# A change to a kernel

A Trainium2 kernel in Tile for eight cores. Each change is traced through the code before it is run; then its result is given, and at the end why.

## The inputs

From the reference program:

~~~python
D_MODEL = 1024
BATCH = 1
SEQ = 128
DEPTH = 1
DEC_BATCH = 1
DEC_SEQ = 1024
PAST_LEN = 128
GRID_W = 64
POS_BASE = 10000.0
D_SSD = 1024
SSD_HEAD_DIM = 64
SSD_HEADS = D_SSD // SSD_HEAD_DIM
SSD_GROUPS = 2
SSD_HPG = SSD_HEADS // SSD_GROUPS
SSD_STATE = 128
SSD_CONV = 3
SSD_CHUNK = 128
SSD_CONV_DIM = D_SSD + 2 * SSD_GROUPS * SSD_STATE
D_SGU = 1024
SGU_GROUPS = 8
SGU_GROUP_DIM = D_SGU // SGU_GROUPS
SGU_CHUNK = 128
D_FF = 4 * D_MODEL
D_IN_PROJ = D_SSD + SSD_CONV_DIM + 2 * SSD_HEADS + 2 * D_SGU + 2 * D_MODEL
DN_ALPHA = (2.0 * DEPTH) ** 0.25
DN_BETA = (8.0 * DEPTH) ** -0.25
EPS = 1e-5
kernel_name = 'hybrid_ssd_sgu_diffusion_step'
~~~

The reference program's inputs, by name, type and shape, before any split over the cores:

~~~text
x_prompt: bfloat16 [1, 128, 1024]
x_sample: bfloat16 [1, 1024, 1024]
state_ssd_fwd: bfloat16 [1, 1, 16, 64, 128]
state_ssd_bwd: bfloat16 [1, 1, 16, 64, 128]
c: bfloat16 [1, 1024]
c_ctx: bfloat16 [1024]
w_ada: bfloat16 [1, 1024, 6144]
b_ada: bfloat16 [1, 6144]
w_in: bfloat16 [1, 1024, 6688]
conv_w: bfloat16 [1, 3, 1536]
conv_b: bfloat16 [1, 1536]
dt_bias_fwd: bfloat16 [1, 16]
dt_bias_bwd: bfloat16 [1, 16]
a_log_fwd: bfloat16 [1, 16]
a_log_bwd: bfloat16 [1, 16]
d_skip: bfloat16 [1, 16]
ssd_norm_w: bfloat16 [1, 1024]
sgu_ln_g: bfloat16 [1, 1024]
sgu_ln_b: bfloat16 [1, 1024]
w_spatial: bfloat16 [1, 8, 128, 128]
b_spatial: bfloat16 [1, 8, 128]
w_proj_a: bfloat16 [1, 1024, 1024]
w_proj_b: bfloat16 [1, 1024, 1024]
w_out: bfloat16 [1, 1024, 1024]
ln1_g: bfloat16 [1, 1024]
ln1_b: bfloat16 [1, 1024]
w_ff1: bfloat16 [1, 1024, 4096]
w_ff2: bfloat16 [1, 4096, 1024]
ln2_g: bfloat16 [1, 1024]
ln2_b: bfloat16 [1, 1024]
~~~

## The kernel

This version passes the check below. Parts that the changes do not touch are left out, as marked.

~~~python
import numpy as np
import ml_dtypes
import concourse.bass as bass
from concourse import mybir
BF = mybir.dt.bfloat16
F32 = mybir.dt.float32
AF = mybir.ActivationFunctionType
ALU = mybir.AluOpType
AX = mybir.AxisListType
GRP = [list(range(8))]
ds = bass.ds
ALPHA = float(2.0 ** 0.25)
EPS = 1e-5
T = 1152
NT = 144
HT = 72
SO = 1
PO = 1027
TW = 1156
def input_shard_spec():
    return {}
def _consts():
# ... lines 23 to 43 left out
def kernel(tc, ins, outs):
# ... lines 45 to 49 left out
    pid = nc.partition_id()
    from contextlib import ExitStack
    def mm(out, lhsT, rhs, start, stop, **kw):
        return pe.matmul(out, lhsT, rhs, start=start, stop=stop, **kw)
    def bc(ap, shape):
        return ap.to_broadcast(shape)
    win = ins["w_in"][0].rearrange("(k p) n -> p k n", p=128)
    wada = ins["w_ada"][0].rearrange("(k p) n -> p k n", p=128)
    SYNC = mybir.DependencyInfo(mybir.DependencyClass.Sync, mybir.DependencyReason.DATA)
    st = ExitStack()
    with st:
        P = st.enter_context(tc.tile_pool(name="P", bufs=1))
        PS = st.enter_context(tc.tile_pool(name="PS", bufs=8, space=bass.MemoryType.PSUM))
        W = st.enter_context(tc.tile_pool(name="W", bufs=4))
        X = st.enter_context(tc.tile_pool(name="X", bufs=1))
        cnt = [0]
        def sm(shape=(128, 512), dt=F32):
            cnt[0] += 1
            return PS.tile(list(shape), dt, name="sm%d" % cnt[0], tag="sm")
        def pt(name, shape, dt=BF, pool_=None, tag=None):
            return (pool_ or P).tile(list(shape), dt, name=name, tag=tag or name)
        mall1 = pt("mall1", [128, 8, 4], F32)
        mall2 = pt("mall2", [128, 8, 8], F32)
        strecv = pt("strecv", [128, 8, 18], F32)
# ... lines 74 to 76 left out
        gsend = pt("gsend", [128, 8, 288])
        gr = pt("gr", [128, 8, 288])
# ... lines 79 to 88 left out
        sems = list(cc.sems)
        def gather(i, out, in_, pat="R p f -> S p R f"):
            inc = cc.remote_dma_broadcast_einops(out, in_, remote_sem=sems[i], repeat=pat)
            cc.wait_inc(sems[i], inc, acquire=[out])
        def a2a(i, out, in_):
            inc = cc.remote_dma_broadcast_einops(out, in_, remote_sem=sems[i], rearrange="R p S f -> S p R f")
            cc.wait_inc(sems[i], inc, acquire=[out])
        A = tc.tile_pool(name="A", bufs=1)
        a = A.__enter__()
        queue = []
        def bulk(out, in_):
            d = sp.dma_start(out=out, in_=in_)
            if len(queue) >= 3:
                tc.add_manual_dep(d.ins, queue[-3].ins.name, SYNC, reason="few loads in flight")
            queue.append(d)
        man = ExitStack()
        ET = mybir.EngineType
# ... lines 106 to 109 left out
        act.dma_start(out=crow[0:8, :], in_=ins["c_ctx"].rearrange("(k p) -> k p", p=128))
        act.dma_start(out=crow[8:16, :], in_=ins["c"][0].rearrange("(k p) -> k p", p=128))
        ada = W.tile([128, 8, 1024], BF, name="ada", tag="w")
        bulk(ada[:, :, 0:256], wada[:, :, ds(pid * 256, 256)])
        pos = pt("pos", [80, 2048], BF, a, tag="Hb")
        bulk(pos[:], pos_d[:])
        bada = pt("bada", [1, 768], BF)
        pool.dma_start(out=bada[:, 0:256], in_=ins["b_ada"][:, ds(pid * 256, 256)])
        xraw = pt("xraw", [128, 9, 1024], BF, X, tag="S4")
        xsv = ins["x_sample"][0].rearrange("(c p) f -> p c f", p=128)
# ... lines 120 to 122 left out
        wblk = {}
        offs = {"x": pid * 128 + 1024, "u": pid * 128 + 2592, "z": pid * 128, "ga": pid * 128 + 4640, "gb": pid * 128 + 5664}
        def ldblk(n):
            wblk[n] = pt("w_" + n, [128, 8, 128], BF, a)
            bulk(wblk[n][:], win[:, :, ds(offs[n], 128)])
# ... lines 128 to 140 left out
        def wload(t, src):
            for i in range(4):
                bulk(t[:, 2 * i : 2 * i + 2, :], src[:, 2 * i : 2 * i + 2, :])
            return t
        wi = [0]
        def wslot(src):
            wi[0] += 1
            return wload(W.tile([128, 8, 1024], BF, name="wsl%d" % wi[0], tag="w"), src)
# ... lines 149 to 156 left out
        w_f1.append(wload(X.tile([128, 8, 1024], BF, name="wf11", tag="S4"), f1c(1)))
        ident = cs[:, 0:128]
        U, L, S = cs[:, 128:256], cs[:, 256:384], cs[0:108, 384:420]
        U32 = pt("U32", [128, 128], F32)
        L32 = pt("L32", [128, 128], F32)
        O32 = pt("O32", [128, 128], F32)
        oD = pt("oD", [128, 128], BF)
        ones1 = pt("ones1", [1, 128], BF)
        warm = a.tile([128, 512], BF, name="warm", tag="yt", bufs=2)
        dve.memset(warm[:], 0.0)
        dve.memset(ones1[:], 1.0)
        dve.memset(O32[:], 1.0)
        dve.memset(oD[:], 1.0 / 1024)
        hT = pt("hT", [128, 8, TW], BF, X, tag="S5")
        xT = hT
        pool.memset(hT[:, :, 0:1], 0.0)
        pool.memset(hT[:, :, 1025:1027], 0.0)
        pool.memset(hT[:, :, 1155:1156], 0.0)
        def warmup(n):
            ps = sm()
            for i in range(n):
                mm(ps[:], warm[:, 0:128], warm[:], True, True)
        warmup(6)
        psc = sm((128, 16))
        mm(psc[:], crow[:], ident[0:16, 0:16], True, True)
        sc = pt("sc", [128, 2, 8], BF)
        act.activation(out=sc[:].rearrange("p a k -> p (a k)"), in_=psc[:], func=AF.Silu)
        warmup(4)
        def modcols(i, c0, nb, all_):
            ps = sm((128, 16))
            for b in range(nb):
                o = c0 + 128 * b
                mm(ps[:, 2 * b : 2 * b + 2], bada[:, o : o + 128], ones1[:, 0:2], True, False)
                for k in range(8):
                    mm(ps[:, 2 * b : 2 * b + 2], ada[:, k, o : o + 128], sc[:, :, k], False, k == 7)
            col = pt("mcol%d" % i, [128, 2 * nb], F32)
            dve.tensor_copy(out=col[:], in_=ps[:, 0 : 2 * nb])
            gather(i, all_[:], col[:])
            return all_[:].rearrange("p r (b t) -> p (r b) t", t=2)
        mod1 = modcols(0, 0, 2, mall1)
        R = pt("R", [21, 128], BF)
        pool.dma_start(out=R[0:3, :], in_=ins["conv_w"][0][:, ds(pid * 128, 128)])
        pool.dma_start(out=R[15:16, :], in_=ins["conv_b"][:, ds(pid * 128, 128)])
        for t in range(3):
            pool.dma_start(out=R[3 + 4 * t : 7 + 4 * t, :], in_=ins["conv_w"][0][t, 1024:1536].rearrange("(q p) -> q p", p=128))
        pool.dma_start(out=R[16:20, :], in_=ins["conv_b"][0, 1024:1536].rearrange("(q p) -> q p", p=128))
        pool.dma_start(out=R[20:21, :], in_=ins["sgu_ln_g"][:, ds(pid * 128, 128)])
        dtb = pt("dtb", [128, 4], BF)
        alg = pt("alg", [128, 4], BF)
        for i, n in enumerate(["fwd", "bwd"]):
            pool.dma_start(out=dtb[:, 2 * i : 2 * i + 2], in_=bc(ins["dt_bias_" + n][:, ds(pid * 2, 2)], [128, 2]))
            pool.dma_start(out=alg[:, 2 * i : 2 * i + 2], in_=bc(ins["a_log_" + n][:, ds(pid * 2, 2)], [128, 2]))
        dsk = pt("dsk", [128, 1], BF)
        for h in range(2):
            pool.dma_start(out=dsk[64 * h : 64 * h + 64, :], in_=bc(ins["d_skip"][:, ds(pid * 2 + h, 1)], [64, 1]))
        pool.dma_start(out=bada[:, 256:768], in_=ins["b_ada"][:, ds(2048 + pid * 512, 512)])
        for g in range(2):
            b = sm()
            for k in range(4):
                mm(b[:, 128 * k : 128 * k + 128], xraw[:, 8, 512 * g + 128 * k : 512 * g + 128 * k + 128], ident, True, True)
            act.copy(out=xT[:, 4 * g : 4 * g + 4, PO : PO + 128], in_=b[:].rearrange("p (k t) -> p k t", k=4))
        for h in range(2):
            for k in range(8):
                b = sm()
                mm(b[:], pos[:, 128 * k : 128 * k + 128], pos[:, 1024 + 512 * h : 1536 + 512 * h], True, False, skip_group_check=True)
                for c in range(4):
                    mm(b[:, 128 * c : 128 * c + 128], xraw[:, 4 * h + c, 128 * k : 128 * k + 128], ident, False, c == 3, skip_group_check=True)
                o = SO + 512 * h
                if k % 2:
                    dve.tensor_copy(out=xT[:, k, o : o + 512], in_=b[:])
                else:
                    act.copy(out=xT[:, k, o : o + 512], in_=b[:])
        xa = pt("xa", [128, 8, NT], BF)
        xah = xa[:].rearrange("p k (a x) -> p k a x", a=2)
        pool.tensor_scalar(out=xah[:, :, :, 0:64], in0=xT[:, :, ds(pid * 128 + SO, 128)].rearrange("p k (a x) -> p k a x", a=2), scalar1=ALPHA, scalar2=1.0, op0=ALU.mult, op1=ALU.mult)
        pool.tensor_scalar(out=xah[:, :, :, 64:72], in0=xT[:, :, ds(pid * 16 + PO, 16)].rearrange("p k (a x) -> p k a x", a=2), scalar1=ALPHA, scalar2=1.0, op0=ALU.mult, op1=ALU.mult)
        sc1 = pt("sc1", [128, 8, 2], F32)
        dve.tensor_scalar(out=sc1[:], in0=mod1[:, 8:16, :], scalar1=1.0, scalar2=None, op0=ALU.add)
        for k in range(8):
            dve.tensor_scalar(out=hT[:, k, SO : SO + 1024], in0=xT[:, k, SO : SO + 1024], scalar1=sc1[:, k, 1:2], scalar2=mod1[:, k, 1:2], op0=ALU.mult, op1=ALU.add)
            act.activation(out=hT[:, k, PO : PO + 128], in_=xT[:, k, PO : PO + 128], func=AF.Identity, scale=sc1[:, k, 0:1], bias=mod1[:, k, 0:1])
        hown = pt("hown", [128, 8, 148], BF, a)
        dve.tensor_copy(out=hown[:, :, 0:130], in_=hT[:, :, ds(pid * 128, 130)])
        dve.tensor_copy(out=hown[:, :, 130:148], in_=hT[:, :, ds(pid * 16 + PO - 1, 18)])
        dve.tensor_copy(out=U32[:], in_=U)
        dve.tensor_copy(out=L32[:], in_=L)
        PIECES = ((0, 512, SO), (512, 512, SO + 512), (1024, 128, PO))
        def block(w):
            bs = [sm() for _ in range(3)]
            for k in range(8):
                for b, (t0, n, o) in zip(bs, PIECES):
                    mm(b[:, 0:n], w[:, k, :], hT[:, k, o : o + n], k == 0, k == 7)
            return bs
        def piece(w, i):
            t0, n, o = PIECES[i]
            b = sm()
            for k in range(8):
                mm(b[:, 0:n], w[:, k, :], hT[:, k, o : o + n], k == 0, k == 7)
            return b
        bx = block(wblk["x"])
        psb = []
        for half in range(2):
            ps = sm()
            for i in range(2):
                q = 2 * half + i
                for k in range(8):
                    mm(ps[:, 148 * i : 148 * i + 148], (ada[:, k, 768 + 128 * q : 896 + 128 * q] if q < 2 else wC[:, k, 128 * q - 256 : 128 * q - 128]), hown[:, k, :], k == 0, k == 7)
            psb.append(ps)
        psR = sm((128, 64))
        mm(psR[:, 0:21], R[:], ident[0:21, 0:21], True, True)
        pc = pt("pc", [128, 64], F32)
        dve.tensor_copy(out=pc[:, 0:21], in_=psR[:, 0:21])
        cw = lambda b, t: pc[:, (t if b == 0 else 2 + 4 * t + b) : (t if b == 0 else 2 + 4 * t + b) + 1]
        cb = lambda b: pc[:, 15 + b : 16 + b]
        sgg = pc[:, 20:21]
        cv = pt("cv", [128, T], F32, a)
        xc = pt("xc", [128, T], BF, a)
        for b, (t0, n, o) in zip(bx, PIECES):
            act.activation(out=cv[:, t0 : t0 + n], in_=b[:, 0:n], func=AF.Identity, scale=cw(0, 1), bias=cb(0))
        def tap(lo, n, b, o, t):
            dve.scalar_tensor_tensor(out=cv[:, lo : lo + n], in0=b[:, o : o + n], scalar=cw(0, t), in1=cv[:, lo : lo + n], op0=ALU.mult, op1=ALU.add)
        bcsend = pt("bcsend", [128, 8, 288], BF, P, tag="gsend")
        bcv = bcsend[:].rearrange("p (g s) (w x) -> p g s w x", g=2, w=2)
        tb = [a.tile([128, 146], F32, name="cvb%d" % q, tag="cvb", bufs=4) for q in range(4)]
# ... lines 281 to 283 left out
        for b, (t0, n, o) in zip(bx, PIECES):
# ... lines 285 to 294 left out
        for q in range(4):
            s = a.tile([128, 146], BF, name="sil%d" % q, tag="sil", bufs=2)
# ... lines 297 to 322 left out
        for g in range(3):
            b = sm()
            for i in range(3):
                c = 3 * g + i
                o = SO + 128 * c if c < 8 else PO
                for k in range(8):
                    mm(b[:, 132 * i : 132 * i + 132], hT[:, k, o : o + 128], wv[:, k, :], k == 0, k == 7)
            vv = b[:, 0:396].rearrange("p (c n) -> p c n", c=3)
            for d in range(2):
                dve.tensor_tensor(out=dtr[:, d, 3 * g : 3 * g + 3], in0=vv[:, :, 128 + 2 * d : 130 + 2 * d], in1=bc(dtbf[:, 2 * d : 2 * d + 2].unsqueeze(1), [128, 3, 2]), op=ALU.add)
            act.activation(out=v[:, 3 * g : 3 * g + 3, :], in_=vv[:, :, 0:128], func=AF.Gelu)
        vst = pt("vst", [128, 2, 9], F32, a)
        vsq = pt("vsq", [128, 9, 128], BF, a, tag="vq")
        dve.tensor_reduce(out=vst[:, 0, :], in_=v[:], axis=AX.X, op=ALU.add)
        dve.tensor_tensor(out=vsq[:], in0=v[:], in1=v[:], op=ALU.mult)
        dve.tensor_reduce(out=vst[:, 1, :], in_=vsq[:], axis=AX.X, op=ALU.add)
        gather(3, strecv[:], vst[:].rearrange("p a c -> p (a c)"))
        u = pt("u", [128, T], BF, a)
        for b, (t0, n, o) in zip(block(wblk["u"]), PIECES):
            act.activation(out=u[:, t0 : t0 + n], in_=b[:, 0:n], func=AF.Gelu)
        mod2 = modcols(1, 256, 4, mall2)
        f36 = lambda t: t[:].rearrange("p d c h -> p (d c h)")
        dt = pt("dt", [128, 2, 9, 2], F32, a)
        act.activation(out=f36(dt), in_=f36(dtr), func=AF.Softplus)
        ea = pt("ea", [128, 4], F32)
        act.activation(out=ea[:], in_=alg[:], func=AF.Exp)
        zb = [piece(wblk["z"], i) for i in range(3)]
        groups = ((0, 4), (4, 4), (8, 1))
        xt = pt("xt", [128, 9, 128], BF, a, tag="hown")
        xst = pt("xst", [128, 2, 9, 128], BF, a)
        xdt = pt("xdt", [128, 2, 9, 128], BF, a, tag="cv")
        Bt = pt("Bt", [128, 9, 128], BF, a)
        G = pt("G", [128, 9, 128], BF, a)
        for c0, n in groups:
            ps = sm()
            for c in range(n):
                mm(ps[:, 128 * c : 128 * c + 128], xc[:, 128 * (c0 + c) : 128 * (c0 + c) + 128], ident, True, True)
            act.copy(out=xt[:, c0 : c0 + n].rearrange("p c n -> p (c n)"), in_=ps[:, 0 : 128 * n])
        aa = pt("aa", [128, 2, 9, 2], F32, a)
        for d in range(2):
            dve.tensor_tensor(out=aa[:, d], in0=dt[:, d], in1=bc(ea[:, 2 * d : 2 * d + 2].unsqueeze(1), [128, 9, 2]), op=ALU.mult)
        pn = sm((128, 512))
        mm(pn[:, 0:18], U32[:], aa[:, 0].rearrange("p c h -> p (c h)"), True, True)
        mm(pn[:, 18:36], L32[:], aa[:, 1].rearrange("p c h -> p (c h)"), True, True)
        mm(pn[:, 36:72], O32[:], f36(aa), True, True)
        nac = pt("nac", [128, 72], F32, a)
        dve.tensor_copy(out=nac[:], in_=pn[:, 0:72])
        etot = pt("etot", [128, 2, 9, 2], F32, a)
        act.activation(out=f36(etot), in_=nac[:, 36:72], func=AF.Exp, scale=-1.0)
        de = pt("de", [128, 36], F32, a)
        dve.tensor_tensor(out=de[:], in0=nac[:, 0:36], in1=nac[:, 36:72], op=ALU.subtract)
        act.activation(out=de[:], in_=de[:], func=AF.Exp)
        wst = pt("wst", [128, 2, 9, 2], F32, a)
        dve.tensor_tensor(out=f36(wst), in0=f36(dt), in1=de[:], op=ALU.mult)
        n3 = pt("n3", [128, 108], BF, a)
        r1 = pt("r1", [128, 36], F32, a)
        dve.tensor_copy(out=n3[:, 0:36], in_=nac[:, 0:36])
        dve.tensor_tensor(out=r1[:], in0=nac[:, 0:36], in1=n3[:, 0:36], op=ALU.subtract)
        dve.tensor_copy(out=n3[:, 36:72], in_=r1[:])
        dve.tensor_tensor(out=n3[:, 72:108], in0=r1[:], in1=n3[:, 36:72], op=ALU.subtract)
        def wx(eng, dst, wt, d, c0, n):
            eng.tensor_tensor(out=dst[:, d, c0 : c0 + n].rearrange("p c (h q) -> p c h q", h=2), in0=xt[:, c0 : c0 + n].rearrange("p c (h q) -> p c h q", h=2), in1=bc(wt[:, d, c0 : c0 + n].unsqueeze(3), [128, n, 2, 64]), op=ALU.mult)
        for c0, n in groups:
            for d in range(2):
                wx(pool, xdt, dt, d, c0, n)
        zs = pt("zs", [128, T], BF, a)
        for b, (t0, n, o) in zip(zb, PIECES):
            act.activation(out=zs[:, t0 : t0 + n], in_=b[:, 0:n], func=AF.Tanh, scale=0.5)
        n3T = pt("n3T", [108, 128], BF, a)
        j3T = pt("j3T", [108, 128], BF, a)
        p3 = sm((108, 128))
        mm(p3[:], n3[:], ident, True, True)
        dve.tensor_copy(out=n3T[:], in_=p3[:])
        dve.tensor_scalar(out=j3T[:], in0=p3[:], scalar1=-1.0, scalar2=None, op0=ALU.mult)
        Bp8 = pt("Bp8", [128, 2, 128], BF, a)
        for w in range(2):
            dve.tensor_copy(out=Bp8[:, w, :].rearrange("p (r t) -> p r t", r=8), in_=bcr[:, :, 144 * w + 128 : 144 * w + 144])
        Bf = lambda c: bcr[:, c, 0:128] if c < 8 else Bp8[:, 0, :]
        Cf = lambda c: bcr[:, c, 144:272] if c < 8 else Bp8[:, 1, :]
        for c0, n in groups:
            ps = sm()
            for c in range(n):
                mm(ps[:, 128 * c : 128 * c + 128], Bf(c0 + c), ident, True, True)
            act.copy(out=Bt[:, c0 : c0 + n].rearrange("p c n -> p (c n)"), in_=ps[:, 0 : 128 * n])
            for d in range(2):
                wx(dve, xst, wst, d, c0, n)
        for c0, n in groups:
            ps = sm()
            for c in range(n):
                mm(ps[:, 128 * c : 128 * c + 128], Bf(c0 + c), Cf(c0 + c), True, True)
            act.copy(out=G[:, c0 : c0 + n].rearrange("p c n -> p (c n)"), in_=ps[:, 0 : 128 * n])
        for b, (t0, n, o) in zip(zb, PIECES):
            dve.scalar_tensor_tensor(out=zs[:, t0 : t0 + n], in0=zs[:, t0 : t0 + n], scalar=1.0, in1=b[:, 0:n], op0=ALU.add, op1=ALU.mult)
        S4 = S.rearrange("p (d c h) -> p d c h", d=2, c=9)
        pbt, EAt, Et = {}, {}, {}
        def pb_a(c):
            pb = pbt[c] = sm()
            for d in range(2):
                for h in range(2):
                    q = 2 * d + h
                    i = d * 18 + c * 2 + h
                    mm(pb[:, 128 * q : 128 * q + 128], bc(S[:, i : i + 1], [108, 128]), n3T[:], q == 0, False, skip_group_check=True)
            if c < 8:
                EA = EAt[c] = a.tile([128, 4, 128], BF, name="EA%d" % c, tag="EA", bufs=4)
                act.activation(out=EA[:].rearrange("p q i -> p (q i)"), in_=pb[:], func=AF.Exp)
        def pb_b(c):
            pb = pbt[c]
            mm(pb[:].rearrange("p (d h i) -> p d h i", d=2, h=2), j3T[:], bc(S4[:, :, c, :].unsqueeze(3), [108, 2, 2, 128]), False, False, skip_group_check=True)
            mm(pb[:], ident, cs[:, 420:932], False, True, skip_group_check=True)
            E = Et[c] = a.tile([128, 4, 128], BF, name="E%d" % c, tag="E", bufs=4)
            act.activation(out=E[:].rearrange("p q i -> p (q i)"), in_=pb[:], func=AF.Exp)
        def muls(c):
            if c < 8:
                dve.tensor_tensor(out=EAt[c][:], in0=EAt[c][:], in1=bc(Cf(c).unsqueeze(1), [128, 4, 128]), op=ALU.mult)
            dve.tensor_tensor(out=Et[c][:], in0=Et[c][:], in1=bc(G[:, c, :].unsqueeze(1), [128, 4, 128]), op=ALU.mult)
        pb_a(0)
        pb_a(1)
        dec = pt("dec", [128, 2, 2, 8], F32, a)
        pool.memset(dec[:, :, :, 0:1], 0.0)
        for s in range(7):
            pool.tensor_copy(out=dec[:, 0, :, s + 1], in_=etot[:, 0, s, :])
            pool.tensor_copy(out=dec[:, 1, :, s + 1], in_=etot[:, 1, 7 - s, :])
        Hb = pt("HB", [128, 2, 2, 512], BF, a, tag="Hb")
        for d in range(2):
            for h in range(2):
                ss = sm()
                sv = ss[:].rearrange("p (e c) -> p e c", c=8)
                hq = slice(64 * h, 64 * h + 64)
                mm(sv[:, :, 0], h0[:, d, :], ident[:, hq], True, True)
                for s in range(7):
                    c = s if d == 0 else 7 - s
                    mm(sv[:, :, s + 1], Bt[:, c, :], xst[:, d, c, hq], True, True)
                dcx = a.tile([128, 64, 8], F32, name="dcx%d%d" % (d, h), tag="dcx", bufs=2)
                pool.tensor_copy(out=dcx[:], in_=bc(dec[:, d, h, :].unsqueeze(1), [128, 64, 8]))
                dve.tensor_tensor_scan(out=Hb[:, d, h, :], data0=dcx[:].rearrange("p e c -> p (e c)"), data1=ss[:], initial=0.0, op0=ALU.mult, op1=ALU.add)
        Hv = Hb[:].rearrange("p d h (e c) -> p d h e c", c=8)
        def ydst(base, c0, n):
            t = ysend[:, :, base : base + 144].rearrange("p s (a x) -> p s a x", a=2)
            return t[:, c0 : c0 + n, :, 0:64] if n == 4 else t[:, :, :, 64:72]
        def ysrc(t, n):
            return t.rearrange("p (s a x) -> p s a x", s=4 if n == 4 else 8, a=2)
        gv = gsend[:].rearrange("p s (w a x) -> p s w a x", w=2, a=2)
        def gate(w, i):
            b = piece(wblk["gb" if w else "ga"], i)
            t0, m, o = PIECES[i]
            s0 = t0 // 128
            if m == 512:
                act.activation(out=gv[:, s0 : s0 + 4, w, :, 0:64], in_=b[:, 0:m].rearrange("p (s a x) -> p s a x", s=4, a=2), func=AF.Tanh, scale=0.5)
            else:
                act.activation(out=gv[:, :, w, :, 64:72], in_=b[:, 0:m].rearrange("p (s a x) -> p s a x", s=8, a=2), func=AF.Tanh, scale=0.5)
        pys = {}
        def y_c(c):
            if c % 4 == 0:
                pys[c // 4] = sm()
            py = pys[c // 4]
            steps = 4 if c < 8 else 2
            for si in range(steps):
                d = si % 2
                for h in range(2):
                    o = py[64 * h : 64 * h + 64, 128 * (c % 4) : 128 * (c % 4) + 128]
                    hq = slice(64 * h, 64 * h + 64)
                    if si < 2:
                        mm(o, xdt[:, d, c, hq], Et[c][:, 2 * d + h, :], si == 0, si == steps - 1)
                    else:
                        mm(o, Hv[:, d, h, :, c if d == 0 else 7 - c], EAt[c][:, 2 * d + h, :], False, si == steps - 1)
            if c in (3, 7, 8):
                c0, n = groups[(3, 7, 8).index(c)]
                yt = a.tile([128, 512], BF, name="yt%d" % c0, tag="yt", bufs=2)
                w = 128 * n
                dve.scalar_tensor_tensor(out=yt[:, 0:w], in0=xc[:, 128 * c0 : 128 * c0 + w], scalar=dsf[:], in1=py[:, 0:w], op0=ALU.mult, op1=ALU.add)
                dve.tensor_tensor(out=ydst(0, c0, n), in0=ysrc(yt[:, 0:w], n), in1=ysrc(zs[:, 128 * c0 : 128 * c0 + w], n), op=ALU.mult)
        def sgu_stats():
            mv = pt("mv", [128, 18], F32, a)
            dve.tensor_reduce(out=mv[:], in_=strecv[:].rearrange("p r c -> p c r"), axis=AX.X, op=ALU.add)
            dve.tensor_scalar(out=mv[:], in0=mv[:], scalar1=1.0 / 1024, scalar2=None, op0=ALU.mult)
            var = pt("var", [128, 9], F32, a)
            dve.tensor_tensor(out=var[:], in0=mv[:, 0:9], in1=mv[:, 0:9], op=ALU.mult)
            dve.tensor_tensor(out=var[:], in0=mv[:, 9:18], in1=var[:], op=ALU.subtract)
            dve.tensor_scalar(out=var[:], in0=var[:], scalar1=0.0, scalar2=EPS, op0=ALU.max, op1=ALU.add)
            act.activation(out=var[:], in_=var[:], func=AF.Sqrt)
            dve.reciprocal(out=var[:], in_=var[:])
            vn = pt("vn", [128, 9, 128], BF, a, tag="vq")
            for c in range(9):
                dve.tensor_scalar(out=vn[:, c, :], in0=v[:, c, :], scalar1=mv[:, c : c + 1], scalar2=var[:, c : c + 1], op0=ALU.subtract, op1=ALU.mult)
            ps = sm()
            mm(ps[:, 0:128], wsp[:], ident, True, True)
            WT = pt("WT", [128, 128], BF)
            act.copy(out=WT[:], in_=ps[:, 0:128])
            mm(ps[:, 128:256], bln[:], WT[:], True, False)
            mm(ps[:, 128:256], ones1[:], bsp[:], False, True)
            Tm = pt("Tm", [128, 128], F32)
            act.copy(out=Tm[:], in_=ps[:, 128:256])
            return vn, WT, Tm
        def sgu(c0, n):
            ps = sm()
            for c in range(n):
                mm(ps[:, 128 * c : 128 * c + 128], vn[:, c0 + c, :], WT[:], True, True)
            sg = a.tile([128, 512], BF, name="sg%d" % c0, tag="yt", bufs=2)
            w = 128 * n
            dve.scalar_tensor_tensor(out=sg[:, 0:w].rearrange("p (c i) -> p c i", c=n), in0=ps[:, 0:w].rearrange("p (c i) -> p c i", c=n), scalar=sgg, in1=bc(Tm[:].unsqueeze(1), [128, n, 128]), op0=ALU.mult, op1=ALU.add)
            dve.tensor_tensor(out=ydst(144, c0, n), in0=ysrc(sg[:, 0:w], n), in1=ysrc(u[:, 128 * c0 : 128 * c0 + w], n), op=ALU.mult)
        pb_b(0)
        pb_a(2)
        muls(0)
        gate(0, 0)
        pb_b(1)
        pb_a(3)
        muls(1)
        y_c(0)
        gate(0, 1)
        for c in range(2, 9):
            pb_b(c)
            if c + 2 < 9:
                pb_a(c + 2)
            muls(c)
            y_c(c - 1)
            if c == 2:
                gate(0, 2)
            if c == 3:
                vn, WT, Tm = sgu_stats()
            if 5 <= c <= 7:
                sgu(*groups[c - 5])
        y_c(8)
        a2a(5, yr[:], ysend[:])
        ps = sm()
        for d in range(2):
            mm(ps[:, 128 * d : 128 * d + 128], xst[:, d, 8, :], Bt[:, 8, :], True, True)
        for i in range(3):
            gate(1, i)
        act.copy(out=hsend[:], in_=ps[:, 0:256])
        a2a(6, gr[:], gsend[:])
        gather(4, hr[:], hsend[:])
        psR = sm((128, 64))
# ... lines 556 to 561 left out
        w_f1.append(wload(X.tile([128, 8, 1024], BF, name="wf12", tag="S5"), f1c(2)))
        Bp = st.enter_context(tc.tile_pool(name="Bp", bufs=1, reuse_waits="tile"))
        w_f1.append(wload(Bp.tile([128, 8, 1024], BF, name="wf13", tag="wf13"), f1c(3)))
        w_f2 = [wslot(f2v[i]) for i in range(4)]
        def bt(name, shape, dt=BF, tag=None, bufs=1):
            return Bp.tile(list(shape), dt, name=name, tag=tag or name, bufs=bufs)
        H8 = [128, 8, HT]
        def expand(name, src):
            t = bt(name, H8, BF)
            pool.tensor_copy(out=t[:, :, 0:64], in_=bc(src[:, :, 1:2], [128, 8, 64]))
            pool.tensor_copy(out=t[:, :, 64:72], in_=bc(src[:, :, 0:1], [128, 8, 8]))
            return t
# ... lines 574 to 583 left out
        def half(t, w, i, k=None):
            o = 144 * w + HT * i
            return t[:, :, o : o + HT] if k is None else t[:, k, o : o + HT]
        def dense(w, rhs):
            bs = [sm(), sm()]
            for f in range(8):
                o = HT * (f % 4)
                for k in range(8):
                    mm(bs[f // 4][:, o : o + HT], w[:, k, 128 * f : 128 * f + 128], rhs(k), k == 0, k == 7)
            return [(b[:, 0 : 4 * HT].rearrange("p (f t) -> p f t", f=4), slice(4 * j, 4 * j + 4)) for j, b in enumerate(bs)]
        ysq = bt("ysq", [128, 8, NT], BF, tag="sq", bufs=2)
        dve.tensor_tensor(out=ysq[:], in0=yr[:, :, 0:144], in1=yr[:, :, 0:144], op=ALU.mult)
        ps = sm()
        for k in range(8):
            mm(ps[:, 0:NT], oD[:], ysq[:, k, :], k == 0, k == 7)
        rs = bt("rs", [128, NT], F32)
        dve.tensor_scalar(out=rs[:], in0=ps[:, 0:NT], scalar1=4 * EPS, scalar2=None, op0=ALU.add)
        act.activation(out=rs[:], in_=rs[:], func=AF.Sqrt, scale=4.0)
        dve.reciprocal(out=rs[:], in_=rs[:])
        yn = bt("yn", [128, 8, NT], BF, tag="ff1")
        for i in range(2):
            pool.tensor_tensor(out=half(yn, 0, i), in0=half(yr, 0, i), in1=bc(nw.unsqueeze(2), H8), op=ALU.mult)
        gars = bt("gars", [128, 8, NT], BF)
        dve.scalar_tensor_tensor(out=gars[:], in0=gr[:, :, 0:144], scalar=1.0, in1=bc(rs[:].unsqueeze(1), [128, 8, NT]), op0=ALU.add, op1=ALU.mult)
        gbh = bt("gbh", [128, 8, NT], BF)
        dve.tensor_scalar(out=gbh[:], in0=gr[:, :, 144:288], scalar1=0.5, scalar2=0.5, op0=ALU.mult, op1=ALU.add)
        mg = bt("mg", [128, 8, NT])
        m2 = [bt("m2%d" % i, H8, F32) for i in range(2)]
        def proj_b(i):
            for pv, fs in dense(w_pb, lambda k: half(yr, 1, i, k)):
                dve.tensor_tensor(out=m2[i][:, fs, :], in0=pv, in1=half(gbh, 0, i)[:, fs, :], op=ALU.mult)
        def proj_a(i):
            m1 = bt("m1%d" % i, H8, F32, tag="tm", bufs=2)
            for pv, fs in dense(w_pa, lambda k: half(yn, 0, i, k)):
                dve.tensor_tensor(out=m1[:, fs, :], in0=pv, in1=half(gars, 0, i)[:, fs, :], op=ALU.mult)
                dve.tensor_tensor(out=half(mg, 0, i)[:, fs, :], in0=m1[:, fs, :], in1=m2[i][:, fs, :], op=ALU.add)
        def resid(outs_, gt, res, xp, i, sq=None):
            tmp = bt("tm%s" % cnt[0], H8, F32, tag="tm", bufs=2)
            for pv, fs in outs_:
                dve.tensor_tensor(out=tmp[:, fs, :], in0=pv, in1=gt[:, fs, :], op=ALU.mult)
                dve.tensor_tensor(out=half(xp, 0, i)[:, fs, :], in0=tmp[:, fs, :], in1=half(res, 0, i)[:, fs, :], op=ALU.add)
                if sq is not None:
                    act.activation(out=sq[:, fs, :], in_=half(xp, 0, i)[:, fs, :], func=AF.Square)
# ... lines 627 to 631 left out
        def ln1(i):
# ... lines 633 to 637 left out
            for k in range(8):
                mm(ps[:, HT : 2 * HT], oD[:], sq[:, k, :], k == 0, k == 7)
            mn = bt("mn%d" % i, [128, HT], BF)
            vr = bt("vr%d" % i, [128, HT], F32)
            act.copy(out=mn[:], in_=ps[:, 0:HT])
            m2_ = bt("mq%d" % i, [128, HT], F32)
            act.activation(out=m2_[:], in_=ps[:, 0:HT], func=AF.Square)
            dve.tensor_tensor(out=vr[:], in0=ps[:, HT : 2 * HT], in1=m2_[:], op=ALU.subtract)
            dve.tensor_scalar(out=vr[:], in0=vr[:], scalar1=0.0, scalar2=EPS, op0=ALU.max, op1=ALU.add)
            rb = bt("rb%d" % i, [128, HT], F32)
            act.activation(out=vr[:], in_=vr[:], func=AF.Sqrt)
            dve.reciprocal(out=rb[:], in_=vr[:])
            xh = bt("xh%d" % i, H8, BF)
            dve.tensor_tensor(out=xh[:], in0=half(x1, 0, i), in1=bc(mn[:].unsqueeze(1), H8), op=ALU.subtract)
            dve.tensor_tensor(out=xh[:], in0=xh[:], in1=bc(rb[:].unsqueeze(1), H8), op=ALU.mult)
            t = bt("ht%d" % i, H8, BF, tag="ht")
            dve.tensor_tensor(out=t[:], in0=xh[:], in1=s2x[:], op=ALU.mult)
            dve.tensor_tensor(out=half(h2, 0, i), in0=t[:], in1=t2x[:], op=ALU.add)
            for k in range(8):
                pool.tensor_scalar(out=half(x1a, 0, i, k), in0=xh[:, k, :], scalar1=ag[:, k : k + 1], scalar2=ag[:, 8 + k : 9 + k], op0=ALU.mult, op1=ALU.add)
        proj_b(0)
        proj_b(1)
# ... lines 660 to 664 left out
        def ff1(s, i):
            for pv, fs in dense(w_f1[s], lambda k: half(h2, 0, i, k)):
                rl = bt("rl%d" % cnt[0], [128, 4, HT], BF, tag="rl", bufs=3)
                act.activation(out=rl[:], in_=pv, func=AF.Relu)
                dve.tensor_tensor(out=ff[i][:, 8 * s + fs.start : 8 * s + fs.stop, :], in0=rl[:], in1=rl[:], op=ALU.mult)
        def ff2(i):
            bs = [sm(), sm()]
            for s in range(4):
                for k in range(8):
                    for f in range(8):
                        o = HT * (f % 4)
                        mm(bs[f // 4][:, o : o + HT], w_f2[s][:, k, 128 * f : 128 * f + 128], ff[i][:, 8 * s + k, :],
                           s == 0 and k == 0 and f % 4 == 0, s == 3 and k == 7, skip_group_check=True)
            return [(b[:, 0 : 4 * HT].rearrange("p (f t) -> p f t", f=4), slice(4 * j, 4 * j + 4)) for j, b in enumerate(bs)]
        x2 = bt("x2", [128, 8, NT], BF, tag="mg")
        fin = [bt("fin%d" % i, [HT, 1024], BF, tag=("gars", "gbh")[i]) for i in range(2)]
        def out_half(i):
# ... lines 682 to 684 left out
            for j in range(2):
                ps = sm()
                for k in range(4):
                    mm(ps[0:HT, 128 * k : 128 * k + 128], half(x2, 0, i, 4 * j + k), ident, True, True)
                dve.bn_stats(out=stt[:, j, :], in_=ps[0:HT, :])
                bs.append(ps)
            mvr = bt("mvr%d" % i, [HT, 2], F32)
            dve.bn_aggr(out=mvr[:], in_=stt[:].rearrange("p j s -> p (j s)"))
            r = bt("r%d" % i, [HT, 1], F32)
            dve.tensor_scalar(out=r[:], in0=mvr[:, 1:2], scalar1=EPS, scalar2=None, op0=ALU.add)
            act.activation(out=r[:], in_=r[:], func=AF.Sqrt)
            dve.reciprocal(out=r[:], in_=r[:])
            t = bt("ft%d" % i, [HT, 1024], BF, tag="m2%d" % i)
            for j in range(2):
                c = slice(512 * j, 512 * j + 512)
                dve.tensor_scalar(out=t[:, c], in0=bs[j][0:HT, :], scalar1=mvr[:, 0:1], scalar2=r[:], op0=ALU.subtract, op1=ALU.mult)
                dve.tensor_tensor(out=t[:, c], in0=t[:, c], in1=l2[:, 0, c], op=ALU.mult)
                dve.tensor_tensor(out=fin[i][:, c], in0=t[:, c], in1=l2[:, 1, c], op=ALU.add)
        ff1(0, 0)
        ff1(1, 0)
# ... lines 705 to 711 left out
        xr = [X.tile([HT, 8, 1024], BF, name="xr%d" % i, tag="S%d" % (4 + i)) for i in range(2)]
# ... lines 713 to 722 left out
~~~

## The check

Each version is built for the chip and then run in the instruction-level simulator with its race detector on. The run must end, and the outputs must be finite and agree with the reference within bounds. A version can fail by a data race, a semaphore race, a deadlock, NaN or inf, wrong values, a read of memory that it has not written, or a refusal by the build. The simulator fills memory that was never written with NaN and refuses most reads of bytes that still belong to an earlier tile. Tile gives a tile its slot at its first write; tiles of one tag take their slots in the order in which the code first writes them, while other ready work may be reordered; a deadlock over slots is found when the kernel is built.

## Change 1, to the kernel above

~~~diff
--- before.py
+++ after.py
@@ -110,6 +110,8 @@
         act.dma_start(out=crow[0:8, :], in_=ins["c_ctx"].rearrange("(k p) -> k p", p=128))
         act.dma_start(out=crow[8:16, :], in_=ins["c"][0].rearrange("(k p) -> k p", p=128))
         ada = W.tile([128, 8, 1024], BF, name="ada", tag="w")
+        xT = W.tile([128, 8, 1024], BF, name="xT", tag="w")
+        dve.memset(xT[:, 7, 1023:1024], 0.0)
         bulk(ada[:, :, 0:256], wada[:, :, ds(pid * 256, 256)])
         pos = pt("pos", [80, 2048], BF, a, tag="Hb")
         bulk(pos[:], pos_d[:])
@@ -168,7 +170,7 @@
         dve.memset(O32[:], 1.0)
         dve.memset(oD[:], 1.0 / 1024)
         hT = pt("hT", [128, 8, TW], BF, X, tag="S5")
-        xT = hT
+        xTp = pt("xTp", [128, 8, 128], BF, a, tag="zs")
         pool.memset(hT[:, :, 0:1], 0.0)
         pool.memset(hT[:, :, 1025:1027], 0.0)
         pool.memset(hT[:, :, 1155:1156], 0.0)
@@ -181,7 +183,7 @@
         mm(psc[:], crow[:], ident[0:16, 0:16], True, True)
         sc = pt("sc", [128, 2, 8], BF)
         act.activation(out=sc[:].rearrange("p a k -> p (a k)"), in_=psc[:], func=AF.Silu)
-        warmup(4)
+        warmup(8)
         def modcols(i, c0, nb, all_):
             ps = sm((128, 16))
             for b in range(nb):
@@ -194,6 +196,7 @@
             gather(i, all_[:], col[:])
             return all_[:].rearrange("p r (b t) -> p (r b) t", t=2)
         mod1 = modcols(0, 0, 2, mall1)
+        warmup(8)
         R = pt("R", [21, 128], BF)
         pool.dma_start(out=R[0:3, :], in_=ins["conv_w"][0][:, ds(pid * 128, 128)])
         pool.dma_start(out=R[15:16, :], in_=ins["conv_b"][:, ds(pid * 128, 128)])
@@ -214,27 +217,27 @@
             b = sm()
             for k in range(4):
                 mm(b[:, 128 * k : 128 * k + 128], xraw[:, 8, 512 * g + 128 * k : 512 * g + 128 * k + 128], ident, True, True)
-            act.copy(out=xT[:, 4 * g : 4 * g + 4, PO : PO + 128], in_=b[:].rearrange("p (k t) -> p k t", k=4))
+            act.copy(out=xTp[:, 4 * g : 4 * g + 4, :], in_=b[:].rearrange("p (k t) -> p k t", k=4))
         for h in range(2):
             for k in range(8):
                 b = sm()
                 mm(b[:], pos[:, 128 * k : 128 * k + 128], pos[:, 1024 + 512 * h : 1536 + 512 * h], True, False, skip_group_check=True)
                 for c in range(4):
                     mm(b[:, 128 * c : 128 * c + 128], xraw[:, 4 * h + c, 128 * k : 128 * k + 128], ident, False, c == 3, skip_group_check=True)
-                o = SO + 512 * h
+                o = 512 * h
                 if k % 2:
                     dve.tensor_copy(out=xT[:, k, o : o + 512], in_=b[:])
                 else:
                     act.copy(out=xT[:, k, o : o + 512], in_=b[:])
-        xa = pt("xa", [128, 8, NT], BF)
-        xah = xa[:].rearrange("p k (a x) -> p k a x", a=2)
-        pool.tensor_scalar(out=xah[:, :, :, 0:64], in0=xT[:, :, ds(pid * 128 + SO, 128)].rearrange("p k (a x) -> p k a x", a=2), scalar1=ALPHA, scalar2=1.0, op0=ALU.mult, op1=ALU.mult)
-        pool.tensor_scalar(out=xah[:, :, :, 64:72], in0=xT[:, :, ds(pid * 16 + PO, 16)].rearrange("p k (a x) -> p k a x", a=2), scalar1=ALPHA, scalar2=1.0, op0=ALU.mult, op1=ALU.mult)
         sc1 = pt("sc1", [128, 8, 2], F32)
         dve.tensor_scalar(out=sc1[:], in0=mod1[:, 8:16, :], scalar1=1.0, scalar2=None, op0=ALU.add)
         for k in range(8):
-            dve.tensor_scalar(out=hT[:, k, SO : SO + 1024], in0=xT[:, k, SO : SO + 1024], scalar1=sc1[:, k, 1:2], scalar2=mod1[:, k, 1:2], op0=ALU.mult, op1=ALU.add)
-            act.activation(out=hT[:, k, PO : PO + 128], in_=xT[:, k, PO : PO + 128], func=AF.Identity, scale=sc1[:, k, 0:1], bias=mod1[:, k, 0:1])
+            dve.tensor_scalar(out=hT[:, k, SO : SO + 1024], in0=xT[:, k, :], scalar1=sc1[:, k, 1:2], scalar2=mod1[:, k, 1:2], op0=ALU.mult, op1=ALU.add)
+            act.activation(out=hT[:, k, PO : PO + 128], in_=xTp[:, k, :], func=AF.Identity, scale=sc1[:, k, 0:1], bias=mod1[:, k, 0:1])
+        xa = pt("xa", [128, 8, NT], BF)
+        xah = xa[:].rearrange("p k (a x) -> p k a x", a=2)
+        pool.tensor_scalar(out=xah[:, :, :, 0:64], in0=xT[:, :, ds(pid * 128, 128)].rearrange("p k (a x) -> p k a x", a=2), scalar1=ALPHA, scalar2=1.0, op0=ALU.mult, op1=ALU.mult)
+        pool.tensor_scalar(out=xah[:, :, :, 64:72], in0=xTp[:, :, ds(pid * 16, 16)].rearrange("p k (a x) -> p k a x", a=2), scalar1=ALPHA, scalar2=1.0, op0=ALU.mult, op1=ALU.mult)
         hown = pt("hown", [128, 8, 148], BF, a)
         dve.tensor_copy(out=hown[:, :, 0:130], in_=hT[:, :, ds(pid * 128, 130)])
         dve.tensor_copy(out=hown[:, :, 130:148], in_=hT[:, :, ds(pid * 16 + PO - 1, 18)])
@@ -253,6 +256,10 @@
             for k in range(8):
                 mm(b[:, 0:n], w[:, k, :], hT[:, k, o : o + n], k == 0, k == 7)
             return b
+        psR = sm((128, 64))
+        mm(psR[:, 0:21], R[:], ident[0:21, 0:21], True, True)
+        pc = pt("pc", [128, 64], F32)
+        dve.tensor_copy(out=pc[:, 0:21], in_=psR[:, 0:21])
         bx = block(wblk["x"])
         psb = []
         for half in range(2):
@@ -262,10 +269,6 @@
                 for k in range(8):
                     mm(ps[:, 148 * i : 148 * i + 148], (ada[:, k, 768 + 128 * q : 896 + 128 * q] if q < 2 else wC[:, k, 128 * q - 256 : 128 * q - 128]), hown[:, k, :], k == 0, k == 7)
             psb.append(ps)
-        psR = sm((128, 64))
-        mm(psR[:, 0:21], R[:], ident[0:21, 0:21], True, True)
-        pc = pt("pc", [128, 64], F32)
-        dve.tensor_copy(out=pc[:, 0:21], in_=psR[:, 0:21])
         cw = lambda b, t: pc[:, (t if b == 0 else 2 + 4 * t + b) : (t if b == 0 else 2 + 4 * t + b) + 1]
         cb = lambda b: pc[:, 15 + b : 16 + b]
         sgg = pc[:, 20:21]
@@ -331,12 +334,6 @@
             for d in range(2):
                 dve.tensor_tensor(out=dtr[:, d, 3 * g : 3 * g + 3], in0=vv[:, :, 128 + 2 * d : 130 + 2 * d], in1=bc(dtbf[:, 2 * d : 2 * d + 2].unsqueeze(1), [128, 3, 2]), op=ALU.add)
             act.activation(out=v[:, 3 * g : 3 * g + 3, :], in_=vv[:, :, 0:128], func=AF.Gelu)
-        vst = pt("vst", [128, 2, 9], F32, a)
-        vsq = pt("vsq", [128, 9, 128], BF, a, tag="vq")
-        dve.tensor_reduce(out=vst[:, 0, :], in_=v[:], axis=AX.X, op=ALU.add)
-        dve.tensor_tensor(out=vsq[:], in0=v[:], in1=v[:], op=ALU.mult)
-        dve.tensor_reduce(out=vst[:, 1, :], in_=vsq[:], axis=AX.X, op=ALU.add)
-        gather(3, strecv[:], vst[:].rearrange("p a c -> p (a c)"))
         u = pt("u", [128, T], BF, a)
         for b, (t0, n, o) in zip(block(wblk["u"]), PIECES):
             act.activation(out=u[:, t0 : t0 + n], in_=b[:, 0:n], func=AF.Gelu)
@@ -365,14 +362,18 @@
         mm(pn[:, 0:18], U32[:], aa[:, 0].rearrange("p c h -> p (c h)"), True, True)
         mm(pn[:, 18:36], L32[:], aa[:, 1].rearrange("p c h -> p (c h)"), True, True)
         mm(pn[:, 36:72], O32[:], f36(aa), True, True)
-        nac = pt("nac", [128, 72], F32, a)
-        dve.tensor_copy(out=nac[:], in_=pn[:, 0:72])
-        etot = pt("etot", [128, 2, 9, 2], F32, a)
-        act.activation(out=f36(etot), in_=nac[:, 36:72], func=AF.Exp, scale=-1.0)
+        for s in range(7):
+            mm(pn[:, 72 + 2 * s : 74 + 2 * s], O32[:], aa[:, 1, 7 - s, :], True, True)
+        nac = pt("nac", [128, 86], F32, a)
+        dve.tensor_copy(out=nac[:], in_=pn[:, 0:86])
+        dec = pt("dec", [128, 2, 2, 8], F32, a)
+        pool.memset(dec[:, :, :, 0:1], 0.0)
+        for d, o in ((0, 36), (1, 72)):
+            act.activation(out=dec[:, d, :, 1:8], in_=nac[:, o : o + 14].rearrange("p (c h) -> p h c", h=2), func=AF.Exp, scale=-1.0)
         de = pt("de", [128, 36], F32, a)
         dve.tensor_tensor(out=de[:], in0=nac[:, 0:36], in1=nac[:, 36:72], op=ALU.subtract)
         act.activation(out=de[:], in_=de[:], func=AF.Exp)
-        wst = pt("wst", [128, 2, 9, 2], F32, a)
+        wst = pt("wst", [128, 2, 9, 2], BF, a)
         dve.tensor_tensor(out=f36(wst), in0=f36(dt), in1=de[:], op=ALU.mult)
         n3 = pt("n3", [128, 108], BF, a)
         r1 = pt("r1", [128, 36], F32, a)
@@ -380,11 +381,21 @@
         dve.tensor_tensor(out=r1[:], in0=nac[:, 0:36], in1=n3[:, 0:36], op=ALU.subtract)
         dve.tensor_copy(out=n3[:, 36:72], in_=r1[:])
         dve.tensor_tensor(out=n3[:, 72:108], in0=r1[:], in1=n3[:, 36:72], op=ALU.subtract)
+        vst = pt("vst", [128, 2, 9], F32, a)
+        vsq = pt("vsq", [128, 9, 128], BF, a, tag="vq")
+        dve.tensor_reduce(out=vst[:, 0, :], in_=v[:], axis=AX.X, op=ALU.add)
+        dve.tensor_tensor(out=vsq[:], in0=v[:], in1=v[:], op=ALU.mult)
+        dve.tensor_reduce(out=vst[:, 1, :], in_=vsq[:], axis=AX.X, op=ALU.add)
+        gather(3, strecv[:], vst[:].rearrange("p a c -> p (a c)"))
         def wx(eng, dst, wt, d, c0, n):
             eng.tensor_tensor(out=dst[:, d, c0 : c0 + n].rearrange("p c (h q) -> p c h q", h=2), in0=xt[:, c0 : c0 + n].rearrange("p c (h q) -> p c h q", h=2), in1=bc(wt[:, d, c0 : c0 + n].unsqueeze(3), [128, n, 2, 64]), op=ALU.mult)
-        for c0, n in groups:
-            for d in range(2):
-                wx(pool, xdt, dt, d, c0, n)
+        def decays(d, h):
+            t = a.tile([128, 64, 8], F32, name="dcx%d%d" % (d, h), tag="dcx", bufs=2)
+            pool.tensor_copy(out=t[:], in_=bc(dec[:, d, h, :].unsqueeze(1), [128, 64, 8]))
+            return t
+        dcs = [decays(0, 0), decays(0, 1)]
+        for d in range(2):
+            wx(pool, xdt, dt, d, 0, 4)
         zs = pt("zs", [128, T], BF, a)
         for b, (t0, n, o) in zip(zb, PIECES):
             act.activation(out=zs[:, t0 : t0 + n], in_=b[:, 0:n], func=AF.Tanh, scale=0.5)
@@ -394,6 +405,16 @@
         mm(p3[:], n3[:], ident, True, True)
         dve.tensor_copy(out=n3T[:], in_=p3[:])
         dve.tensor_scalar(out=j3T[:], in0=p3[:], scalar1=-1.0, scalar2=None, op0=ALU.mult)
+        gv = gsend[:].rearrange("p s (w a x) -> p s w a x", w=2, a=2)
+        def gate(w, i):
+            b = piece(wblk["gb" if w else "ga"], i)
+            t0, m, o = PIECES[i]
+            s0 = t0 // 128
+            if m == 512:
+                act.activation(out=gv[:, s0 : s0 + 4, w, :, 0:64], in_=b[:, 0:m].rearrange("p (s a x) -> p s a x", s=4, a=2), func=AF.Tanh, scale=0.5)
+            else:
+                act.activation(out=gv[:, :, w, :, 64:72], in_=b[:, 0:m].rearrange("p (s a x) -> p s a x", s=8, a=2), func=AF.Tanh, scale=0.5)
+        gate(0, 0)
         Bp8 = pt("Bp8", [128, 2, 128], BF, a)
         for w in range(2):
             dve.tensor_copy(out=Bp8[:, w, :].rearrange("p (r t) -> p r t", r=8), in_=bcr[:, :, 144 * w + 128 : 144 * w + 144])
@@ -411,8 +432,6 @@
             for c in range(n):
                 mm(ps[:, 128 * c : 128 * c + 128], Bf(c0 + c), Cf(c0 + c), True, True)
             act.copy(out=G[:, c0 : c0 + n].rearrange("p c n -> p (c n)"), in_=ps[:, 0 : 128 * n])
-        for b, (t0, n, o) in zip(zb, PIECES):
-            dve.scalar_tensor_tensor(out=zs[:, t0 : t0 + n], in0=zs[:, t0 : t0 + n], scalar=1.0, in1=b[:, 0:n], op0=ALU.add, op1=ALU.mult)
         S4 = S.rearrange("p (d c h) -> p d c h", d=2, c=9)
         pbt, EAt, Et = {}, {}, {}
         def pb_a(c):
@@ -435,13 +454,9 @@
             if c < 8:
                 dve.tensor_tensor(out=EAt[c][:], in0=EAt[c][:], in1=bc(Cf(c).unsqueeze(1), [128, 4, 128]), op=ALU.mult)
             dve.tensor_tensor(out=Et[c][:], in0=Et[c][:], in1=bc(G[:, c, :].unsqueeze(1), [128, 4, 128]), op=ALU.mult)
+        gate(0, 1)
         pb_a(0)
         pb_a(1)
-        dec = pt("dec", [128, 2, 2, 8], F32, a)
-        pool.memset(dec[:, :, :, 0:1], 0.0)
-        for s in range(7):
-            pool.tensor_copy(out=dec[:, 0, :, s + 1], in_=etot[:, 0, s, :])
-            pool.tensor_copy(out=dec[:, 1, :, s + 1], in_=etot[:, 1, 7 - s, :])
         Hb = pt("HB", [128, 2, 2, 512], BF, a, tag="Hb")
         for d in range(2):
             for h in range(2):
@@ -452,24 +467,20 @@
                 for s in range(7):
                     c = s if d == 0 else 7 - s
                     mm(sv[:, :, s + 1], Bt[:, c, :], xst[:, d, c, hq], True, True)
-                dcx = a.tile([128, 64, 8], F32, name="dcx%d%d" % (d, h), tag="dcx", bufs=2)
-                pool.tensor_copy(out=dcx[:], in_=bc(dec[:, d, h, :].unsqueeze(1), [128, 64, 8]))
+                dcx = dcs.pop(0) if dcs else decays(d, h)
                 dve.tensor_tensor_scan(out=Hb[:, d, h, :], data0=dcx[:].rearrange("p e c -> p (e c)"), data1=ss[:], initial=0.0, op0=ALU.mult, op1=ALU.add)
+        for b, (t0, n, o) in zip(zb, PIECES):
+            dve.scalar_tensor_tensor(out=zs[:, t0 : t0 + n], in0=zs[:, t0 : t0 + n], scalar=1.0, in1=b[:, 0:n], op0=ALU.add, op1=ALU.mult)
+        pb_b(0)
+        for c0, n in groups[1:]:
+            for d in range(2):
+                wx(pool, xdt, dt, d, c0, n)
         Hv = Hb[:].rearrange("p d h (e c) -> p d h e c", c=8)
         def ydst(base, c0, n):
             t = ysend[:, :, base : base + 144].rearrange("p s (a x) -> p s a x", a=2)
             return t[:, c0 : c0 + n, :, 0:64] if n == 4 else t[:, :, :, 64:72]
         def ysrc(t, n):
             return t.rearrange("p (s a x) -> p s a x", s=4 if n == 4 else 8, a=2)
-        gv = gsend[:].rearrange("p s (w a x) -> p s w a x", w=2, a=2)
-        def gate(w, i):
-            b = piece(wblk["gb" if w else "ga"], i)
-            t0, m, o = PIECES[i]
-            s0 = t0 // 128
-            if m == 512:
-                act.activation(out=gv[:, s0 : s0 + 4, w, :, 0:64], in_=b[:, 0:m].rearrange("p (s a x) -> p s a x", s=4, a=2), func=AF.Tanh, scale=0.5)
-            else:
-                act.activation(out=gv[:, :, w, :, 64:72], in_=b[:, 0:m].rearrange("p (s a x) -> p s a x", s=8, a=2), func=AF.Tanh, scale=0.5)
         pys = {}
         def y_c(c):
             if c % 4 == 0:
@@ -521,27 +532,20 @@
             w = 128 * n
             dve.scalar_tensor_tensor(out=sg[:, 0:w].rearrange("p (c i) -> p c i", c=n), in0=ps[:, 0:w].rearrange("p (c i) -> p c i", c=n), scalar=sgg, in1=bc(Tm[:].unsqueeze(1), [128, n, 128]), op0=ALU.mult, op1=ALU.add)
             dve.tensor_tensor(out=ydst(144, c0, n), in0=ysrc(sg[:, 0:w], n), in1=ysrc(u[:, 128 * c0 : 128 * c0 + w], n), op=ALU.mult)
-        pb_b(0)
-        pb_a(2)
-        muls(0)
-        gate(0, 0)
-        pb_b(1)
-        pb_a(3)
-        muls(1)
-        y_c(0)
-        gate(0, 1)
-        for c in range(2, 9):
-            pb_b(c)
+        for c in range(9):
+            if c:
+                pb_b(c)
             if c + 2 < 9:
                 pb_a(c + 2)
             muls(c)
-            y_c(c - 1)
+            if c:
+                y_c(c - 1)
+            if c == 1:
+                gate(0, 2)
             if c == 2:
-                gate(0, 2)
-            if c == 3:
                 vn, WT, Tm = sgu_stats()
-            if 5 <= c <= 7:
-                sgu(*groups[c - 5])
+            if 4 <= c <= 6:
+                sgu(*groups[c - 4])
         y_c(8)
         a2a(5, yr[:], ysend[:])
         ps = sm()
~~~

### Trace

1. Hunks in order.
 - xT becomes its own W tile (tag "w", 4 slots) with a one-column DVE memset.
 - hT keeps tag S5; xTp is new in tag "zs".
 - warmup(4) becomes warmup(8), and a warmup(8) follows modcols(0): tag "sm".
 - The transposes write xT at offset 512h and xTp; the modulation reads them; xa moves after it.
 - psR/pc move ahead of block x.
 - The vst/vsq/gather(3) block moves after n3, behind modcols(1).
 - pn gains columns 72..85, nac grows to 86, etot goes, and dec is written by Exp; wst becomes bf16.
 - Two dcx tiles come early; xdt is split into the first group and the rest.
 - gate moves up; gate(0,0) and gate(0,1) run before the states.
 - The final zs multiplication moves behind the scans, and pb_b(0) behind that.
 - The main loop runs from c = 0, with sgu_stats at 2 and sgu at 4..6.

2. Who writes xT before its reads? For h = 0, o = 0 and columns 0..511 are copied for k = 0..7; h = 1 copies 512..1023. Even k goes through ACT, odd k through DVE. The memset column (k = 7, 1023) is rewritten by `dve.tensor_copy` at k = 7, h = 1, and Tile orders that overlap. The modulation reads `xT[:, k, :]`, all 1024 columns. xa on core 7 reads `ds(pid * 128, 128)`, columns 896..1023, in bounds. The shift by SO is removed on both sides, so the columns agree.

3. Who writes xTp? g = 0 writes k 0..3 and g = 1 writes k 4..7, 128 columns each. On core 7 xa reads 112..127. xTp takes 2048 bytes and zs takes 2304, so the tag does not grow. The zs first write is the Tanh, after the z pieces; its slot wait covers the ACT and Pool reads of xTp. Neither read depends on zs, so no cycle forms.

4. Does hT still have every column? The modulation writes 1..1024 and 1027..1154; the Pool memsets give 0, 1025..1026 and 1155. These are all 1156 columns. xa formerly had to precede the in-place scaling; with separate tiles its later place still reads unscaled x.

5. Can the extra "w" tile close a cycle? The first writes are the xT memset and the ada load, two of four slots. Lines 149-156 are left out, so the number of wslot calls there is not printed. If there are three, the third waits for xT or ada. xT is freed by the modulation and xa, which need xraw, pos, ident and mod1. pos and the first ada columns are queued in printed lines ahead of the wslots; the loads of ident and xraw fall in unprinted lines. Each `add_manual_dep` points back to `queue[-3]`, so a delayed load holds only later ones. After it, ada and the three released weights supply the four w_f2 slots, the same demand as before. No printed line makes xT wait for a later weight load.

6. Is pc correct when early? R is filled by rows 0..2, 3..14, 15, 16..19 and 20, all issued in code before psR. The bank is freed by the copy, ahead of bx and psb. The additional warmups write complete groups into banks that nobody reads and read the memset warm tile; the next "yt" tile comes at y_c(3).

7. Do the decays match? Old: `dec[:, 0, :, s + 1]` from etot chunk s, and direction 1 from chunk 7-s. New d = 0: nac 36..49 holds chunks 0..6 as (c h), rearranged to h, c into columns 1..8 exclusive. For d = 1, s = 0 puts chunk 7 in columns 72..73, s = 3 puts chunk 4 in 78..79, and s = 6 puts chunk 1 in 84..85. Both sides are [128,2,7], and Exp has scale -1. Column 0 keeps its memset.

8. Could those seven matmuls harm nac columns 0..71? Each has start and stop True on its own columns. The Trainium skill's PSUM page says the start flag clears written-bits over the bank, not data; the earlier groups are complete, so nothing is overwritten. The copy reads 86 columns, all written, of a 512-column bank. etot has no remaining printed use; unprinted lines are not guessed at.

9. Does bf16 wst change values too far? It is one relative rounding near 2^-9, and its product was already stored in bf16 xst. The DVE operands are legal in SBUF. Small risk only.

10. Collectives: gather(1) now precedes gather(3). They use sems[1] and sems[3], separate counters, and separate destinations mall2 and strecv. Every core runs the same order. strecv is read in sgu_stats at c = 2, after gather(3) and its `wait_inc(... acquire=[out])`. vsq and vn still share "vq" in the same order.

11. gsend shares a slot with bcsend. Does the early gate(0,0) overwrite a message still leaving? gsend's first write is that Tanh, and the slot is granted only after bcsend's accessors. The send lies in unprinted lines, before the gather data are used as bcr. Sending bcsend needs nothing from the gate, so waiting there closes no cycle. The gate's weights belong to w_ga, loaded by ldblk.

12. PSUM slots: zb holds three banks until the moved multiplication. Temporary Bt, G and gate banks are freed by ACT copies or Tanh. Then pb(0) and pb(1) make five, and ss(0,0), ss(0,1), ss(1,0) make eight. ss(1,1) waits for the first scan, which needs dcx00, already made, and its own ss data. No scan needs the zs multiplication or pb_b(0). Thus the scans free banks, the multiplication frees zb, and pb_b(0) needs no new bank.

13. dcx has two slots. dcs supplies (0,0) and (0,1); the third, on Pool, waits for scan (0,0), which needs xst from DVE and Bt, neither from later Pool work. The remaining wx calls follow on Pool. y_c(0) to y_c(3) need chunks 0..3 of xdt, written early; y_c(4) at c = 5 needs the second group, issued before the loop. xdt's "cv" slot was already released by the convolution.

14. Main loop. c = 0: pb_b(0) is done, then pb_a(2) and muls(0). c = 1: pb_b(1), pb_a(3), muls(1), y_c(0), gate(0,2). At c = 2, EA4 reuses EA0's slot after y_c(0). At c = 4, y_c(3) takes a "yt" slot and sgu(0) the other; sgu at 5 and 6, then y_c(7) at 8 and y_c(8), rotate them. E4 at c = 4 follows y_c(0). pb tiles number at most two, pys two, with temporaries below eight. gate(0,2), the third piece, and all zs ranges remain written before a2a.

15. No fault follows from the printed lines. The riskiest new access is xT in the four-slot weight tag: a stalled load could hold the queue. It is closed by `bulk` dependencies running backwards and by xT's last readers, the modulation and xa. The forecast is that the version should pass, with a residual risk of a slot deadlock in the unprinted load order.

Verdict before the run: it passes the check (chance of passing: 84 in 100).

### Result

The version passed the check.

## Why change 1 passed

A near version deadlocked:

~~~text
concourse.bass_interp.DeadlockException: Deadlock detected!
Tile sm16_345 (needed by I-346, InstMatmult from kernel.py::53) is waiting for a slot of tag 'sm' of pool 'PS' (bufs=8); all of that tag's slots are held by sm10_303, sm11_310, sm12_317, sm13_324, sm14_331, sm15_338, sm8_289, sm9_296.
Tile wsl4_181 (needed by I-182, InstDMACopy from kernel.py::100) is waiting for a slot of tag 'w' of pool 'W' (bufs=4); all of that tag's slots are held by ada_136, wsl1_166, wsl2_171, wsl3_176.
If the tiles on a line above must be live at the same time, raise bufs= for their tag or give some of them another tag.
[cut]
~~~

From that version to this one (the hunks that bear on the fault; 3 others are left out):

~~~diff
--- before.py
+++ after.py
@@ -111,4 +111,6 @@
         act.dma_start(out=crow[8:16, :], in_=ins["c"][0].rearrange("(k p) -> k p", p=128))
         ada = W.tile([128, 8, 1024], BF, name="ada", tag="w")
+        xT = W.tile([128, 8, 1024], BF, name="xT", tag="w")
+        dve.memset(xT[:, 7, 1023:1024], 0.0)
         bulk(ada[:, :, 0:256], wada[:, :, ds(pid * 256, 256)])
         pos = pt("pos", [80, 2048], BF, a, tag="Hb")
@@ -169,5 +171,4 @@
         dve.memset(oD[:], 1.0 / 1024)
         hT = pt("hT", [128, 8, TW], BF, X, tag="S5")
-        xT = W.tile([128, 8, 1024], BF, name="xT", tag="w")
         xTp = pt("xTp", [128, 8, 128], BF, a, tag="zs")
         pool.memset(hT[:, :, 0:1], 0.0)
~~~

The easiest place to break was the order of first writes in tag "w", which has four slots. In the near version xT was created after hT and first written by the transpose copies. By then ada, wsl1, wsl2 and wsl3 held all four slots, as the message lists, with wsl4 also waiting. xT could not get a slot, so its copies could not evacuate PSUM. The eight sm tiles sm8 to sm15 stayed held and sm16 waited. Their numbers in the message stand seven apart, which is one tile, five matmuls and one copy: these are the eight banks of the h = 0 transposes, and sm16 is the first of h = 1. The listed holders could not leave: ada is read by the later psb matmuls, whose hown comes from hT and so from xT, and the wsl weights by later phases.

This version makes xT right after ada, and `dve.memset(xT[:, 7, 1023:1024], 0.0)` gives it a first write ahead of every wslot load. The rule comes from the statement on slots under the check: a slot is taken at the first write, in code order within a tag. The column is later rewritten by the k = 7, h = 1 copy, so the zero does no harm. A weight load now waits for xT instead, and xT is freed by the modulation and xa, which need no such load. The printed part of the message has no line for xT; the link follows from the code, since the only readers of those eight banks are the copies into xT, and xT's first write stands behind wsl4's in tag "w".

The reciprocal hunks do not bear on it.

The trace in hindsight. The forecast was right. Step 5 decided it: it placed the memset among the first writes of "w" and named the readers that free xT. It did not say that without the memset xT would come after the wslots. Its case of three wslot calls is not the real one: the message numbers wsl1 to wsl4 in steps of five, one tile and four loads each, so four stand in the left-out lines. Two of them then wait, for the slots of xT and ada, and the sentence that ada and three released weights supply the four w_f2 slots is false: the four weights supply them.

The count in step 12 is right: three zb banks and two pb banks are five, and three ss banks make eight. In step 14 "E4 at c = 4 follows y_c(0)" is right, since E has four slots.

Steps 5, 8 and 11 rested partly on left-out lines (the wslot count, the uses of etot, the send of bcsend). The pass settles the slot doubts for build and simulator; a chip run was not run.

To carry over. When a tile joins a tag whose slots long-lived weight loads also take, check whether its first write stands before those loads in the code, and that its last readers need none of the loads it displaces.
